# A change to a kernel

A Trainium2 kernel in raw Bass. Each change is traced through the code before it is run; then its result is given, and at the end why.

## The inputs

From the reference program:

~~~python
D_MODEL = 1024
BATCH = 1
SEQ = 256
DEPTH = 1
HEAD_DIM = 64
N_HEADS_A = 8
N_KV_A = 2
GQA_GROUP = N_HEADS_A // N_KV_A
N_HEADS_B = 8
WIDTH_A = N_HEADS_A * HEAD_DIM
WIDTH_B = N_HEADS_B * HEAD_DIM
KV_WIDTH_A = N_KV_A * HEAD_DIM
IN_WIDTH = WIDTH_A + 2 * KV_WIDTH_A + 3 * WIDTH_B
D_FF = 2816
CONV_WIDTH = 3
GRID_W = 64
ROPE_THETA = 10000.0
ROPE_AXIS_DIM = HEAD_DIM // 2
Q_BLOCK = 128
DIL_BLOCK = 64
DILATED_PATTERNS = ((128, 1), (512, 4), (2048, 16))
NORM_EPS = 1e-6
NEG_INF = -1e30
DEPTH_2 = 2
CTX_LEN = 256
ATT_HEADS = 8
ATT_HEAD_DIM = 64
ATT_QK_DIM = ATT_HEADS * 2 * ATT_HEAD_DIM
ATT_V_DIM = ATT_HEADS * 2 * ATT_HEAD_DIM
ROPE_BASE = 10000.0
ROPE_PAIRS = ATT_HEAD_DIM // 4
SSD_D_INNER = 2 * D_MODEL
SSD_HEAD_DIM = 64
SSD_HEADS = SSD_D_INNER // SSD_HEAD_DIM
SSD_GROUPS = 8
SSD_STATE = 128
SSD_CONV = 5
SSD_CHUNK = 128
SSD_CONV_DIM = SSD_D_INNER + 2 * SSD_GROUPS * SSD_STATE
D_FF_2 = 4 * D_MODEL
N_BRANCH = 2
N_MOD = 6
_drawn_inputs = setup_inputs
def setup_inputs(seed=0):
    out = dict(first_inputs(seed))
    for name, value in second_inputs(seed + 1).items():
        if name != "x":
            out[name + "_2"] = value
    return out
def setup_inputs(seed=0):
    import zlib
    import numpy as np
    out = dict(_drawn_inputs(seed))
    spreads = {}
    factors = {'conv_b': 4.52,
     'norm_mix_g_2': 4.553,
     'conv_b_2': 8.0,
     'ssd_d_2': 8.0,
     'ssd_norm_g_2': 7.683,
     'lambda_q1_2': 4.79,
     'lambda_k1_2': 8.0,
     'lambda_q2_2': 8.0,
     'lambda_k2_2': 8.0,
     'attn_subln_g_2': 8.0}
    for name, (base, spread) in spreads.items():
        noise = np.random.default_rng([zlib.crc32(name.encode()), seed]).standard_normal(out[name].shape)
        drawn = base * np.exp(spread * noise) if base else spread * noise
        out[name] = __import__('jax').numpy.asarray(drawn.astype(out[name].dtype))
    for name, factor in factors.items():
        out[name] = (out[name] * factor).astype(out[name].dtype)
    return out
~~~

## The kernel

This version passes the check below. Parts that the changes do not touch are left out, as marked.

~~~python
from contextlib import ExitStack, contextmanager
import numpy as np
import concourse.bass as bass
from concourse import mybir
F32 = mybir.dt.float32
F32R = mybir.dt.float32r
ALU = mybir.AluOpType
ACT = mybir.ActivationFunctionType
AX = mybir.AxisListType
P = 128
SEQ = 256
T = 2 * SEQ
D = 1024
KT = D // P
LT = SEQ // P
# ... lines 16 to 18 left out
D_FF = 2816
FFT = D_FF // P
# ... lines 21 to 27 left out
HID = 4096
HIDT = HID // P
YT = SSD_IN // P
N_MOD = 48
SLOTS = 4
SLAB = 2048
# ... lines 34 to 69 left out
    def skip(self, sem, k=1):
        self.n[sem.name] = self.n.get(sem.name, 0) + k
# ... lines 72 to 76 left out
    def made(self, sem, k=1):
        self.skip(sem, k)
        return sem, k
    def need(self, sem, k=1):
        self.skip(sem, k)
        return sem, self.value(sem)
# ... lines 83 to 96 left out
def two_blocks(nc, a, const, out):
    with ExitStack() as ctx:
# ... lines 99 to 102 left out
        PS = ctx.enter_context(nc.psum_tensor("PS", [P, 8, 512], F32))
        n_const = const.shape[1]
        K = sb("constants", [P, n_const])
# ... lines 106 to 129 left out
        ident, heads, ones, turn1, turn2, t_gt, t_lt, t_le, t_ge = (
            K[:, n * P:(n + 1) * P] for n in range(9))
        at = 9 * P
        cos1, sin1, cos2, sin2 = (K[:, at + n * SEQ:at + (n + 1) * SEQ] for n in range(4))
        at += 4 * SEQ
        far = [K[:, at + 2 * q * SEQ:at + (2 * q + 1) * SEQ] for q in range(LT)]
        times_seen = [K[:, at + (2 * q + 1) * SEQ:at + (2 * q + 2) * SEQ] for q in range(LT)]
        by_cond = K[:, at + 2 * LT * SEQ:at + 2 * LT * SEQ + 2]
        rows, pieces = {}, []
        n_rows = 0
        def vector(name, src):
# ... lines 141 to 143 left out
            while k < n:
                m = min(n - k, P - n_rows % P)
                pieces.append((n_rows // P, n_rows % P, m, src[k:k + m, :]))
# ... lines 147 to 185 left out
        of_group = sb("of_group", [P, TT, 7, GH])
        edec = sb("edec", [P, TT, 192])
# ... lines 188 to 195 stand in the diff
        mod_turned = sem("mod_turned")
        mod_read = sem("mod_read")
        tile_ready = sem("tile_ready")
        act_freed = sem("act_freed")
# ... lines 200 to 206 left out
        squares, mean_sq, rms_ready, scaled, shifted = map(
            sem, ("squares", "mean_sq", "rms_ready", "scaled", "shifted"))
        vec_ready, lam_sum, lam_exp, cond_tanh, cond_ready, mods_ready = map(
            sem, ("vec_ready", "lam_sum", "lam_exp", "cond_tanh", "cond_ready", "mods_ready"))
        head_sq, head_ms, head_rms, head_normed, rot_ready, rot_done = map(
            sem, ("head_sq", "head_ms", "head_rms", "head_normed", "rot_ready", "rot_done"))
        s_ready, max_ready, p_ready, a_ready, t_ready, at_ready, o_ready, o_done = map(
            sem, ("s_ready", "max_ready", "p_ready", "a_ready", "t_ready", "at_ready", "o_ready", "o_done"))
        tok_rms, tok_scaled = map(sem, ("tok_rms", "tok_scaled"))
        conv_mid, conv_done, gate_act = map(sem, ("conv_mid", "conv_done", "gate_act"))
        dt_abs, dt_exp, dt_one, dt_ln, dta_ready, dec_ready, dec_exp = map(
            sem, ("dt_abs", "dt_exp", "dt_one", "dt_ln", "dta_ready", "dec_ready", "dec_exp"))
        conv_tanh, chan_ready, z_tanh = map(sem, ("conv_tanh", "chan_ready", "z_tanh"))
        tok_turned, tok_ready, cb_ready, cb_masked, seg_in, seg_ready, e_ready, dtu_ready, m_ready = map(
            sem, ("tok_turned", "tok_ready", "cb_ready", "cb_masked", "seg_in", "seg_ready", "e_ready",
                  "dtu_ready", "m_ready"))
        xw_ready, xd_ready, st_ready, hin_ready, y_ready, y_done = map(
# ... lines 224 to 227 left out
        lo_ready = sem("lo_ready")
# ... lines 229 to 231 left out
        gated, out_ready, stored = map(sem, ("gated", "out_ready", "stored"))
        slab_loaded, slab_freed, slab_used, first_slab = [], [], [], {}
# ... lines 234 to 250 left out
        raw1 = view(big1, 0, 14, SEQ)
        sq1 = view(big2, 0, 14, SEQ)
        v1 = view(mid_v, 0, LT, 640)
        rot1 = view(big1, 14 * SEQ, 3, 2 * SEQ)
        o1 = view(mid_o, 0, LT, D)
# ... lines 256 to 273 left out
        mix_at = [slabs_at("big2"), slabs_at("big2") + [AT["mid_a"] + SLAB, AT["big1"] + SLAB]]
        gate_at = [slabs_at("big2"), slabs_at("big2") + [AT["big1"] + 2 * SLAB, AT["big1"] + 3 * SLAB]]
        mlp_at = [slabs_at("mid_o"), slabs_at("mid_o", "mid_a")]
# ... lines 277 to 287 left out
        ffn_hi, ffn_lo = view(R, AT["big1"], FFT, SEQ), view(R, AT["big2"] + 8 * SEQ, FFT, SEQ)
        up_at, up_rest_at, down_at = slabs_at("mid_o"), slabs_at("mid_a"), slabs_at("mid_a", "mid_o")
        hid_hi, hid_lo = ([view(R, AT[big], YT, T), view(R, AT[big], HIDT, SEQ)] for big in ("big1", "big2"))
# ... lines 291 to 294 left out
        ctanh = [K[:, at:at + T], ctanh_b[:, :]]
        sz = [view(big1, 7168, TT, GW), view(K, at + 4 * SEQ, TT, GW)]
# ... lines 297 to 311 left out
        def y_chunks(l):
            return range(TT) if l == 0 else range(LT)
# ... lines 314 to 317 left out
        def units2(l):
            return [(h, q) for h in range(HEADS) for q in range(TT if l == 0 else LT)]
        UNITS1 = [(kind, hp, q) for kind in "AB" for hp in range(4) for q in range(LT)]
        @block.sync
        def _(sp):
            c = Counts(sp)
# ... lines 324 to 326 left out
            def booked(freed_at, n=1, used_at=None):
                s = len(done) % SLOTS
                loaded[s] += 16 * n
# ... lines 330 to 338 stand in the diff
                    sp.wait_ge(*done[slab - SLOTS])
            def load(parts, tiles_after):
                s = len(done) % SLOTS
                freed(len(done))
                for dst, src in parts(s):
                    sp.dma_start(dst, src).then_inc(slot_loaded[s], 16)
                booked((tile_ready, total[0] + tiles_after), len(parts(s)))
            def load_mods(ada):
# ... lines 347 to 349 left out
                sp.dma_start(slot(s, KT, 256), ada[:, :, j * 256:(j + 1) * 256]).then_inc(slot_loaded[s], 16)
                mods[0] += 1
                booked((mod_ready, mods[0]))
            def slabs(n, kt, width, src, tiles_done, body=SLOTS, parts=None):
# ... lines 354 to 358 left out
                if turns >= 3:
                    slope = tiles_done(2 * body) - tiles_done(body)
                    s0 = len(done) - body
                    with sp.Fori(1, turns) as i:
                        for q in range(body):
                            s = (s0 + q) % SLOTS
                            sp.wait_ge(tile_ready, i * slope + (total[0] + tiles_done(body + q - SLOTS + 1) - slope))
                            for dst, part in parts(s, i * body + q):
                                sp.dma_start(dst, part).then_inc(slot_loaded[s], 16)
# ... lines 368 to 372 left out
            def slabs_and_mods(n, parts, ada, copied=False):
                def turn(j, i, wait):
                    for q in range(2):
                        for m in range(2):
                            s = (s0 + 2 * q + m) % SLOTS
                            wait(q, m)
                            if m == 0:
                                for dst, src in parts(s, j + q):
                                    sp.dma_start(dst, src).then_inc(slot_loaded[s], 16)
                            else:
                                sp.dma_start(slot(s, KT, 256), ada[:, :, bass.ds(j * 256 + (m0 + q) * 256, 256)])\
# ... lines 384 to 386 left out
                with sp.Fori(1, n // 2) as i:
                    turn(i * 2, i, lambda q, m:
                         sp.wait_ge(split_ready, i * 2 + (q - 1)) if m == 0 and copied else
                         sp.wait_ge(tile_ready, i * 4 + (total[0] + 2 * q - 2)) if m == 0 else
                         sp.wait_ge(mod_ready, i * 2 + (mods[0] + q - 1)))
# ... lines 392 to 397 left out
            def wide(w, c0, n, per=2):
                slabs(n, KT, 256, lambda j: w[:, :, bass.ds(j * 256 + c0, 256)], lambda j: per * j)
            wide(w_in, 0, 2)
            slabs(1, KT, 256, None, lambda j: 2 * j, parts=lambda s, j: [
# ... lines 402 to 418 left out
            for l in range(LAYERS):
# ... lines 420 to 443 left out
                with sp.Fori(1, GROUPS) as g:
                    for q in range(4):
                        s = (s0 + q) % SLOTS
                        sp.wait_ge(tile_ready, g * per_group + (total[0] + after[q] - per_group))
                        for dst, src in group_parts(s, q, g):
                            sp.dma_start(dst, src).then_inc(slot_loaded[s], 16)
# ... lines 450 to 478 left out
            sp.wait_ge(out_ready, 4)
            sp.dma_start(out[0].rearrange("(t p) d -> p t d", p=P), view(big2, 0, LT, D)).then_inc(stored, 16)
            sp.wait_ge(stored, 16)
        @block.tensor
        def _(pe):
# ... lines 484 to 489 left out
            def ring_wait(sem):
                _, v = c.need(sem)
# ... lines 492 to 514 left out
            def mod_slab():
                w = slot(weights(), KT, 256)
                b = 5 + mods[0] % 2
                for k in range(KT):
                    g = slice(32 * (k % 4), 32 * (k % 4) + 32)
                    mm = pe.matmul(PS[g, b, 0:256], cact[:, k, :], w[:, k, :], start=(k < 4), stop=(k >= 4))
                mm.then_inc(*c.made(mod_ready))
                n = mods[0] % (N_MOD // 2)
                mods[0] += 1
                if n or c.i is not None:
                    mod_columns(n - 1)
# ... lines 526 to 583 left out
            def to_tokens(n, width, n_tok, freed, parts=None, hi_at=None):
                ring_begin(freed)
                def work(j, i):
                    if parts:
                        w_hi, w_lo = split_weights(hi_at, None, KT, width, 16)
                        passes = [(parts[0], w_hi), (parts[0], w_lo), (parts[1], w_hi)]
                    else:
                        passes = [(hT, slot(weights(), KT, width))]
                    for t in range(n_tok):
                        b = tile[0] % 4
                        ring_wait(freed)
                        for k in range(KT):
                            for n_pass, (x, w) in enumerate(passes):
                                mm = pe.matmul(PS[:, b, 0:width], x[:, k, t * P:(t + 1) * P], w[:, k, :],
                                               start=(k == 0 and n_pass == 0),
                                               stop=(k == KT - 1 and n_pass == len(passes) - 1))
                        mm.then_inc(*c.made(tile_ready))
                        tile[0] += 1
                bodies(n, SLOTS, work, [(tile_ready, SLOTS * n_tok), (freed, SLOTS * n_tok)]
                       + [(q, 16) for q in slot_loaded] + [(split_ready, SLOTS)] * (parts is not None))
                ring_end(freed)
# ... lines 605 to 621 left out
            pe.wait_ge(const_loaded, 16)
            pe.wait_ge(x_loaded, 32)
# ... lines 624 to 626 left out
            pe.wait_ge(vec_loaded, 16 * (len(pieces) + 8))
# ... lines 628 to 633 left out
            pe.wait_ge(*c.need(scaled, KT))
# ... lines 635 to 641 left out
            to_features(2, lat, SEQ, act_freed)
            to_features(1, lat, SEQ, act_freed, loads=4)
            to_tokens(1, 128, LT, act_freed)
            for n in range(3):
# ... lines 646 to 659 stand in the diff
                    pe.wait_ge(*c.need(head_normed, 8))
                if u >= 3:
                    pe.wait_ge(*c.need(p_ready))
                for e in range(2):
# ... lines 664 to 666 left out
                    mm = pe.matmul(PS[:, 2 * (u % 3) + e, 0:SEQ], raw1[r, tq, q * P:(q + 1) * P], raw1[r, tk, :],
# ... lines 668 to 676 left out
            def outputs1(u):
# ... lines 678 to 682 left out
                for e in range(2):
                    h = 2 * hp + e
                    v0 = HD * (h // 4) if kind == "A" else P + HD * h
                    for t in range(LT):
                        mm = pe.matmul(PS[:, 7, e * HD:(e + 1) * HD],
                                       amatT[:, u % 2, (e * LT + t) * P:(e * LT + t + 1) * P],
                                       v1[:, t, v0:v0 + HD], start=(t == 0), stop=(t == LT - 1))
# ... lines 690 to 702 left out
            pe.wait_ge(*c.need(tok_scaled, 2 * LT))
            turn_begin()
            for f in range(KT):
                turn([o1[:, t, f * P:(f + 1) * P] for t in range(LT)])
            turn_end()
            to_features(4, lambda k: mix1[:, k, :], SEQ, dve_freed)
            stage()
            norm(SEQ)
            pe.wait_ge(*c.need(lo_ready, KT))
            c.skip(scaled, KT)
            pe.wait_ge(*c.need(cond_ready))
            for _ in range(2):
                mod_slab()
            to_features(FFT, lambda k: hm_hi[1][:, k, :], SEQ, dve_freed, loads=2, body=2, with_mods=(0, 1),
                        rest=lambda k: hm_lo[:, k, 0:SEQ], hi_at=up_at, lo_at=up_rest_at)
            mods_end()
            splits[0] = 0
            pe.wait_ge(*c.need(conv_done, FFT))
            to_features(2 * KT, lambda k: ffn_hi[:, k, :], SEQ, dve_freed, kt=FFT // 2, width=P, halves=2,
                        rest=lambda k: ffn_lo[:, k, :], hi_at=down_at)
            stage()
            for l in range(LAYERS):
                norm(T)
                pe.wait_ge(*c.need(shifted, 2 * KT))
                c.skip(scaled, 2 * KT)
                n_half = 2 if l == 0 else 1
                q_cols = n_half * SEQ
                pe.wait_ge(*c.need(lo_ready, KT))
                in_parts = dict(rest=lambda k: h_lo[:, k, 0:q_cols], hi_at=mix_at[l])
                hi = lambda k: h_hi[:, k, 0:q_cols]
                to_features(4, hi, q_cols, act_freed, **in_parts)
                to_features(4, lambda k: h_hi[:, k, :], T, act_freed, rest=lambda k: h_lo[:, k, :], hi_at=mix_at[l])
                for n in range(2 * KT):
                    src = qT[l] if n < KT else kT
                    if n >= 4:
                        pe.wait_ge(*c.need(rot_done))
                    pe.matmul(PS[:, 4 + n % 4, 0:SEQ], turn2, src[:, n % KT, 0:SEQ], start=True, stop=True)\
                        .then_inc(*c.made(rot_ready))
                to_tokens(4, 256, TT, act_freed, parts=(h_hi, h_lo), hi_at=mix_at[l])
                to_features(4, hi, q_cols, act_freed, **in_parts)
                pe.wait_ge(*c.need(rot_done, 4))
                units = units2(l)
                def scores2(u):
                    h, q = units[u]
                    k0, nk = (0, T) if q < LT else (SEQ, SEQ)
# ... lines 748 to 754 left out
                def outputs2(u):
                    h, q = units[u]
                    k0, nt = (0, TT) if q < LT else (LT, LT)
# ... lines 758 to 768 left out
                for u in range(n_u + 1):
                    if u + 2 < n_u:
                        scores2(u + 2)
                    if u < n_u:
                        turn_weights(u, TT if units[u][1] < LT else LT)
# ... lines 774 to 799 left out
                pe.wait_ge(*c.need(lo_ready, KT))
# ... lines 801 to 916 left out
                to_features(4, lambda k: hs_hi[:, k, 0:q_cols], q_cols, act_freed, rest=lambda k: hs_lo[:, k, 0:q_cols],
# ... lines 918 to 920 left out
                pe.wait_ge(*c.need(lo_ready, KT))
                c.skip(gated, KT)
                to_features(4, lambda k: merged_hi[l][:, k, :], q_cols, dve_freed, rest=lambda k: merged_lo[l][:, k, :],
                            hi_at=gate_at[l])
                stage()
                norm(q_cols)
                pe.wait_ge(*c.need(lo_ready, n_half * KT))
                c.skip(scaled, n_half * KT)
                h_parts = dict(rest=lambda k: hm_lo[:, k, 0:q_cols], hi_at=mlp_at[l])
                hid_parts = dict(rest=lambda k: hid_lo[l][:, k, :], hi_at=mlp_at[l])
                h_of, hid_of = lambda k: hm_hi[l][:, k, :], lambda k: hid_hi[l][:, k, :]
                if l == 0:
                    for _ in range(2):
                        mod_slab()
                    for half in range(2):
                        to_features(HIDT // 4, h_of, T, dve_freed, body=2, with_mods=(0, 1), **h_parts)
                        pe.wait_ge(*c.need(lo_ready, YT))
                        to_features(KT, hid_of, T, dve_freed, kt=YT, width=P, body=KT, with_mods=mods_after[half], **hid_parts)
                    mods_end()
                else:
                    to_features(HIDT // 2, h_of, SEQ, dve_freed, **h_parts)
                    pe.wait_ge(*c.need(lo_ready, HIDT))
# ... lines 943 to 945 left out
            pe.wait_ge(*c.need(scaled, KT))
            turn_begin()
            for t in range(LT):
# ... lines 949 to 951 left out
        def _(act):
            c = Counts(act)
            tile, bank4, fences = [0], [0], [0]
            for n, p0, m, src in pieces:
                act.dma_start(vstage[p0:p0 + m, n, :], src).then_inc(vec_loaded, 16)
            for name in ("qa_norm_g", "qb_norm_g", "ka_norm_g", "kb_norm_g"):
                r = rows[name]
                for e in range(2):
                    act.dma_start(vstage[r % P:r % P + 1, r // P, e * HD:(e + 1) * HD],
                                  a[name].rearrange("(a b) -> a b", a=1)).then_inc(vec_loaded, 16)
            n_small = 0
            for l in range(LAYERS):
                for n, name in enumerate(("lambda_q1_2", "lambda_k1_2", "lambda_q2_2", "lambda_k2_2")):
                    act.dma_start(lam_in[:, l, n, :], a[name][l:l + 1, :].broadcast_to([P, HD])).then_inc(small_loaded, 16)
                for n, name in enumerate(("dt_bias_f_2", "dt_bias_b_2", "a_log_f_2", "a_log_b_2", "ssd_d_2")):
                    act.dma_start(head_in[:, l, n * 32:(n + 1) * 32], a[name][l:l + 1, :].broadcast_to([P, 32]))\
                        .then_inc(small_loaded, 16)
# ... lines 969 to 979 left out
            def unload(dst, cols, func=ACT.Copy, scale=1.0):
                b = tile[0] % 4
                tile[0] += 1
                act.wait_ge(*c.need(tile_ready))
                act.activation(dst, PS[:, b:b + 1, 0:cols], func, scale=scale).then_inc(*c.made(act_freed))
            def unloads(n, dst, cols, func=ACT.Copy, scale=1.0):
                with c.loop(n // 4, [(tile_ready, 4), (act_freed, 4)]) as i:
                    for j in range(4):
                        unload(dst(i * 4 + j), cols, func, scale)
# ... lines 989 to 991 left out
            def round_slab(slabs, n, at, size=SLAB):
                if n >= len(slabs):
                    return
                act.wait_ge(*slab_loaded[slabs[n]])
                if n >= len(at):
                    act.wait_ge(*slab_used[slabs[n - len(at)]])
                round_part(n, at, slabs[n], size)
# ... lines 999 to 1017 left out
            act.wait_ge(small_loaded, 16 * n_small)
# ... lines 1019 to 1025 left out
            c.skip(scaled, KT)
            def unload_head(j):
# ... lines 1028 to 1031 left out
                act.activation(raw1[:, j, :], PS[:, b, 0:SEQ], ACT.Copy).then_inc(*c.made(act_freed))
# ... lines 1033 to 1038 left out
            for t in range(LT):
                unload(v1[:, t:t + 1, 0:P], P)
            for n in range(3):
                head_roots(n)
# ... lines 1043 to 1053 stand in the diff
                    act.wait_ge(*c.need(a_ready))
                for e in range(2):
                    src = PS[:, 2 * (u % 3) + e, 0:SEQ] if UNITS1[u][0] == "A" else atmp[:, u % 2, e * SEQ:(e + 1) * SEQ]
# ... lines 1057 to 1074 left out
            for t in range(LT):
# ... lines 1076 to 1081 left out
            c.skip(tok_scaled, 2 * LT)
            for f in range(KT):
                turned_to(mix1[:, f, :], SEQ, col("outa_norm_g", f) if f < 4 else col("outb_norm_g", f - 4))
# ... lines 1085 to 1098 stand in the diff
                for e in range(2):
                    b = (tile0 + 2 * j + e) % 4
                    act.wait_ge(*c.need(tile_ready))
# ... lines 1102 to 1109 left out
            for j in range(2):
                taps(j, 0, lambda: round_slab(ups, 2 + j, up_at), first=True)
            turns = FFT // 2 - 2
            with c.loop(turns, [(tile_ready, 4), (conv_mid, 4), (dve_freed, 4), (gate_act, 2), (conv_done, 2),
                                (round_ready, 2)]) as i:
                def round_later(j):
                    (loaded, now), (_, later) = (slab_loaded[ups[4 + j + n]] for n in (0, 2))
                    act.wait_ge(loaded, i * (later - now) + now)
                    round_part(j, up_at, ups[4 + j])
# ... lines 1119 to 1122 left out
            down_words = FFT // 2 * P
            for n in range(len(downs)):
                round_slab(downs, n, down_at, down_words)
            c.skip(conv_done, 2)
            tile[0] += 2 * FFT
# ... lines 1128 to 1130 left out
            for l in range(LAYERS):
                halves = 2 if l == 0 else 1
                q_cols = halves * SEQ
# ... lines 1134 to 1139 stand in the diff
                        h = hT[:, k, e * SEQ:(e + 1) * SEQ]
                        act.activation(h, h, ACT.Identity, bias=mod[:, k, e:e + 1]).then_inc(*c.made(shifted))
                    act.wait_ge(*c.sofar(shifted))
                    act.activation(h_hi[:, k, :], hT[:, k, :], ACT.Copy).then_inc(*c.made(hi_ready))
                if l == 0:
                    unloads(KT, lambda j: qT[l][:, bass.ds(j, 1), :], T, scale=HD ** -0.5)
                    unloads(KT, lambda j: kT[:, bass.ds(j, 1), :], T)
                    with c.loop(4, [(tile_ready, 4), (act_freed, 4)]) as i:
                        for t in range(TT):
# ... lines 1149 to 1158 stand in the diff
                            round_slab(slabs, 3 + j // 2, mix_at[l])
                    for j in range(KT):
                        unload(kT[:, j:j + 1, :], T)
                        if j % 2:
                            round_slab(slabs, 7 + j // 2, mix_at[l])
                    for n in range(4):
                        for t in range(TT):
                            unload(v2[:, t:t + 1, n * 256:(n + 1) * 256], 256)
                        round_slab(slabs, 11 + n, mix_at[l])
                    round_slab(slabs, 15, mix_at[l])
                    for j in range(KT):
                        unload(merged[l][:, j:j + 1, :], SEQ, ACT.Tanh, 0.5)
                units = units2(l)
                def exp2(u):
                    h, q = units[u]
                    nk = T if q < LT else SEQ
# ... lines 1175 to 1188 left out
                for u in range(n_u + 4):
                    if u < n_u:
                        exp2(u)
                    if 1 <= u <= n_u:
                        weightsT(u - 1, T if units[u - 1][1] < LT else SEQ)
# ... lines 1194 to 1200 left out
                if l:
                    for n in range(16, 20):
                        round_slab(slabs, n, mix_at[l])
# ... lines 1204 to 1231 left out
                def conv(g, p, j):
# ... lines 1233 to 1237 left out
                    _, used = c.need(chan_ready)
# ... lines 1239 to 1316 left out
                s0 = first_slab["gs", l]
                slabs = range(s0, s0 + 16)
                if l == 0:
                    unloads(KT, lambda j: gs[:, bass.ds(j, 1), :], T, ACT.Tanh, 0.5)
                else:
                    for n in range(3):
                        round_slab(slabs, n, gate_at[l])
                    for j in range(KT):
                        unload(gs[:, j:j + 1, 0:SEQ], SEQ, ACT.Tanh, 0.5)
                        if j % 2:
                            round_slab(slabs, 3 + j // 2, gate_at[l])
                act.dma_start(merged[l], aside(merged_aside, q_cols)).then_inc(*c.made(taken_back, 16))
                passed(KT)
                for k in range(KT):
                    if l:
                        round_slab(slabs, 7 + k, gate_at[l])
                    act.wait_ge(*c.need(gated))
                    act.activation(merged_hi[l][:, k, :], merged[l][:, k, :], ACT.Copy).then_inc(*c.made(hi_ready))
                if l:
                    round_slab(slabs, 15, gate_at[l])
                passed(KT)
# ... lines 1338 to 1343 stand in the diff
                        act.wait_ge(*c.need(scaled))
                        act.activation(hm_hi[l][:, k, r], hT[:, k, r], ACT.Identity, bias=mod[:, 24 + k, e:e + 1])\
                            .then_inc(*c.made(hi_ready))
                c.skip(lo_ready, 3 * KT + halves * KT)
                def square(n, i, first):
                    act.wait_ge(*c.need(dve_freed))
                    if not first:
                        act.wait_ge(*c.need(lo_ready))
# ... lines 1352 to 1354 left out
                if l == 0:
                    for half in range(2):
                        for n in range(YT):
                            square(n, n, n < 2)
                        c.skip(lo_ready, 2)
# ... lines 1360 to 1369 stand in the diff
                            round_slab(slabs, 3 + n // 2, mlp_at[l])
                    for n in range(3 + HIDT // 2, HIDT):
                        round_slab(slabs, n, mlp_at[l])
                    c.skip(lo_ready, 2)
                    passed(HIDT + KT)
# ... lines 1375 to 1377 left out
            c.skip(scaled, KT)
            res = view(big2, 0, LT, D)
            for t in range(LT):
# ... lines 1381 to 1388 left out
        def _(dve):
# ... lines 1390 to 1397 left out
            def step(ins):
                return ins.then_inc(*c.made(dve_step))
            def bc(ap, n, axis=2):
                return ap.unsqueeze(2).broadcast_to([P, ap.shape[1], n])
            def bc_mid(ap, n):
                return ap.unsqueeze(1).broadcast_to([P, n, ap.shape[1]])
            def norm(gain, cols):
# ... lines 1405 to 1407 left out
                for k in range(KT):
                    for e in range(-(-cols // SEQ)):
                        r = slice(e * SEQ, (e + 1) * SEQ)
                        dve.scalar_tensor_tensor(out=hT[:, k, r], in0=xT[:, k, r], scalar=gain(k, e), in1=rstd[:, r],
                                                 op0=ALU.mult, op1=ALU.mult).then_inc(*c.made(scaled))
# ... lines 1413 to 1427 left out
            def rest_of(lo, x, hi):
                dve.wait_ge(*c.need(hi_ready))
                dve.tensor_tensor(lo, x, hi, ALU.subtract).then_inc(*c.made(lo_ready))
            mods = [0]
            def copy_mods(j):
                n = mods[0] % (N_MOD // 2)
                mods[0] += 1
                dve.wait_ge(*c.need(mod_ready))
                dve.tensor_copy(mod_rows[:, n % 2, :], PS[:, 5 + n % 2, 0:256]).then_inc(*c.made(mod_copied))
                if n or c.i is not None:
                    copy_columns(j - 1)
# ... lines 1439 to 1443 left out
            dve.wait_ge(small_loaded, 16 * 9 * LAYERS)
# ... lines 1445 to 1473 left out
            step(dve.tensor_scalar(q_gain, q_gain, HD ** -0.5, None, ALU.mult))
            stage()
# ... lines 1476 to 1497 stand in the diff
                dve.wait_ge(*c.need(s_ready))
                if kind == "A":
# ... lines 1500 to 1550 left out
            for t in range(LT):
                for e in range(2):
                    h = o1[:, t, e * 512:(e + 1) * 512]
                    dve.tensor_scalar(h, h, stat[:, 144 + 2 * t + e:145 + 2 * t + e], None, ALU.mult).then_inc(*c.made(tok_scaled))
            for k in range(KT):
                b = next_tile()
                dve.tensor_tensor(xT[:, k, 0:SEQ], xT[:, k, 0:SEQ], PS[:, b, 0:SEQ], ALU.add).then_inc(*c.made(dve_freed))
            stage()
            norm(lambda k, e: col("norm2_g", k), SEQ)
            for k in range(KT):
                rest_of(hm_lo[:, k, 0:SEQ], hT[:, k, 0:SEQ], hm_hi[1][:, k, :])
            for j in range(2):
                copy_mods(j)
            tile0 = tile[0]
            with c.loop(FFT // 2, [(tile_ready, 4), (conv_mid, 4), (dve_step, 8), (dve_freed, 4), (gate_act, 2), (conv_done, 2),
                                   (mod_ready, 2), (mod_copied, 2), (mod_turned, 2), (mod_read, 2)]) as i:
                for j in range(2):
                    for e in range(2):
                        b = (tile0 + 2 * j + e) % 4
# ... lines 1570 to 1587 left out
                    copy_mods(i * 2 + (2 + j))
            mods[0] = N_MOD // 2
            copy_columns(N_MOD // 2 - 1)
            tile[0] += 2 * FFT
# ... lines 1592 to 1595 left out
            for l in range(LAYERS):
# ... lines 1597 to 1613 left out
                for n in range(2 * KT):
                    h = (qT[l] if n < KT else kT)[:, n % KT, 0:SEQ]
                    dve.wait_ge(*c.need(rot_ready))
                    if n >= 2:
                        settle(rot_done)
# ... lines 1619 to 1621 left out
                    dve.tensor_tensor(h, h, rot2[:, n % 2, :], ALU.add).then_inc(*c.made(rot_done))
# ... lines 1623 to 1625 left out
                def max2(u):
                    nk = T if units[u][1] < LT else SEQ
# ... lines 1628 to 1671 left out
                dve.wait_ge(act_freed, act_total(l, 1))
# ... lines 1673 to 1698 left out
                dve.tensor_tensor(dta[:, :, :], dt[:, :, :], bc_mid(neg_a[:, l, :], TT), ALU.mult).then_inc(*c.made(dta_ready))
# ... lines 1700 to 1740 left out
                def masks():
# ... lines 1742 to 1744 left out
                    dve.tensor_tensor(cb_up[:, 0:ny, :], cbp, bc_mid(t_ge, ny), ALU.mult).then_inc(*c.made(cb_masked))
# ... lines 1746 to 1838 left out
                dve.wait_ge(act_freed, act_total(l, 2))
# ... lines 1840 to 1852 left out
                next_mods = iter(range(N_MOD // 2))
                def add_gated(gate_of, with_mods=()):
                    for k in range(KT):
# ... lines 1856 to 1862 left out
                        if k in with_mods:
                            copy_mods(next(next_mods))
                add_gated(lambda k, e: hgate[:, k, e:e + 1])
                stage()
                norm(lambda k, e: amlp[:, k, e:e + 1], q_cols)
                for k in range(KT):
                    for e in range(halves):
                        r = slice(e * SEQ, (e + 1) * SEQ)
                        dve.wait_ge(*c.need(hi_ready))
                        dve.scalar_tensor_tensor(out=hm_lo[:, k, r], in0=hT[:, k, r], scalar=mod[:, 24 + k, e:e + 1],
                                                 in1=hm_hi[l][:, k, r], op0=ALU.add, op1=ALU.subtract)\
                            .then_inc(*c.made(lo_ready))
                def hidden(n):
                    b = next_tile()
                    dve.tensor_scalar(relu[l][:, n % 2, :], PS[:, b, 0:q_cols], 0.0, None, ALU.max).then_inc(*c.made(dve_freed))
                    if l == 0 and n % 2:
                        copy_mods(next(next_mods))
                    rest_of(hid_lo[l][:, n, :], relu2[l][:, n % 2, :], hid_hi[l][:, n, :])
                if l == 0:
                    for _ in range(2):
                        copy_mods(next(next_mods))
                    for half in range(2):
                        for n in range(YT):
                            hidden(n)
                        add_gated(lambda k, e: mod[:, 40 + k, e:e + 1], mods_after[half])
                        settle(dve_freed)
                    copy_columns(N_MOD // 2 - 1)
                else:
                    for n in range(HIDT):
# ... lines 1892 to 1896 left out
        def _(pool):
# ... lines 1898 to 1903 left out
            def bc_mid(ap, n):
                return ap.unsqueeze(1).broadcast_to([P, n, ap.shape[1]])
# ... lines 1906 to 1910 left out
            def rests(slabs, at, body=SLOTS, size=SLAB, lo_at=None):
                with c.loop(len(slabs) // body, [(round_ready, body), (split_ready, body)]):
                    for q in range(body):
                        s = slabs[q] % SLOTS
# ... lines 1915 to 1918 left out
            def split(slabs, hi_at):
                def one(q, i, slope, free_slope):
                    s, n = slabs[q] % SLOTS, len(split_slabs)
                    loaded, at = slab_loaded[slabs[q]]
# ... lines 1923 to 1930 left out
                    split_slabs.append(slabs[q])
                body, turns = 4, len(slabs) // 4
                for q in range(body):
                    one(q, 0, 0, 0)
                if turns >= 2:
                    moved = [(slab_loaded[slabs[q + body]][1] - slab_loaded[slabs[q]][1],
                              slab_used[slabs[q + body]][1] - slab_used[slabs[q]][1]) for q in range(body)]
# ... lines 1938 to 1940 left out
                    split_slabs.extend(slabs[2 * body:])
            stage()
            stage()
            rests(range(first_slab["up"], first_slab["up"] + 2 * FFT, 2), up_at, body=2, lo_at=up_rest_at)
            rests(range(first_slab["down"], first_slab["down"] + 2 * KT), down_at, size=FFT // 2 * P)
# ... lines 1946 to 2055 left out
def kernel(**inputs):
# ... lines 2057 to 2066 left out
    const = nc.dram_tensor("in_shape_constants_dram", table.shape, F32, kind="ExternalInput").ap()
# ... lines 2068 to 2071 left out
~~~

## The check

Each version is built for the chip and then run in the instruction-level simulator with its race detector on. The run must end, and the outputs must be finite and agree with the reference within bounds. A version can fail by a data race, a semaphore race, a deadlock, NaN or inf, wrong values, a read of memory that it has not written, or a refusal by the build. The simulator fills memory that was never written with NaN and refuses most reads of bytes that still belong to an earlier tile. The race detector takes semaphore waits and drains, with what follows from them, as order. Queue order serves between TensorE's matmuls and transposes, except in the row-tile case below; on another engine it does not order a compute instruction's write after an earlier compute instruction's read, whatever the distance. It also counts as data races, when nothing orders them, two engines on one PSUM bank and 32-partition quadrant, reads included; two matmuls from different row tiles of one tiling mode into one bank and quadrant; and two Pool instructions in which different Q7 cores both read or both write the same 16 partitions, the cores being counted from each operand's start partition. A wait on an engine's compute instruction covers its earlier compute instructions. Most reads of SBUF or PSUM bytes last written under another tensor's name are refused, padding included.

## Change 1, to the kernel above

~~~diff
--- before.py
+++ after.py
@@ -188,8 +188,8 @@
         rms = ctanh_b[:, :]
         rstd = by_head[:, :, :].rearrange("p t n -> p (t n)")[:, 0:T]
         xin = view(mid_o, 0, TT, D)
-        const_loaded, x_loaded, vec_loaded, small_loaded = map(
-            sem, ("const_loaded", "x_loaded", "vec_loaded", "small_loaded"))
+        const_loaded, tables_loaded, x_loaded, vec_loaded, small_loaded = map(
+            sem, ("const_loaded", "tables_loaded", "x_loaded", "vec_loaded", "small_loaded"))
         slot_loaded = [sem(f"slot_loaded{s}") for s in range(SLOTS)]
         mod_ready = sem("mod_ready")
         mod_copied = sem("mod_copied")
@@ -330,9 +330,11 @@
                 slab_loaded.append((slot_loaded[s], loaded[s]))
                 done.append(freed_at)
                 slab_used.append(used_at or freed_at)
-            sp.dma_start(K[:, :], const).then_inc(const_loaded, 16)
+            sp.dma_start(K[:, 0:3 * P], const[:, 0:3 * P]).then_inc(const_loaded, 16)
             sp.dma_start(xin[:, 0:LT, :], a["x"][0].rearrange("(t p) d -> p t d", p=P)).then_inc(x_loaded, 16)
             sp.dma_start(xin[:, LT:TT, :], a["ctx_2"][0].rearrange("(t p) d -> p t d", p=P)).then_inc(x_loaded, 16)
+            sp.wait_ge(vec_loaded, 16 * (len(pieces) + 8))
+            sp.dma_start(K[:, 3 * P:], const[:, 3 * P:]).then_inc(tables_loaded, 16)
             mods = [0]
             def freed(slab):
                 if slab >= SLOTS:
@@ -646,14 +648,16 @@
                 head_squares(n)
             to_features(4, lat, SEQ, act_freed)
             head_squares(3)
-            to_tokens(2, 256, LT, act_freed)
+            pe.wait_ge(tables_loaded, 16)
+            pe.wait_ge(*c.need(head_normed, 6))
+            for n in range(3):
+                pe.matmul(PS[:, 4 + n, :], turn1, raw1[:, 2 * n:2 * n + 2, :], start=True, stop=True).then_inc(*c.made(rot_ready))
+            to_tokens(1, 256, LT, act_freed)
+            pe.wait_ge(*c.need(rot_done, 3))
             for n in range(4, 7):
                 head_squares(n)
+            to_tokens(1, 256, LT, act_freed)
             c.skip(head_rms, 4)
-            pe.wait_ge(*c.need(head_normed, 6))
-            for n in range(3):
-                pe.matmul(PS[:, n, :], turn1, raw1[:, 2 * n:2 * n + 2, :], start=True, stop=True).then_inc(*c.made(rot_ready))
-            pe.wait_ge(*c.need(rot_done, 3))
             def scores1(u):
                 kind, hp, q = UNITS1[u]
                 if u == UNITS1.index(("B", 0, 0)):
@@ -1043,11 +1047,12 @@
             for j in range(6, 14):
                 unload_head(j)
             head_roots(3)
-            for n in range(2):
-                for t in range(LT):
-                    unload(v1[:, t:t + 1, P + n * 256:P + (n + 1) * 256], 256)
+            for t in range(LT):
+                unload(v1[:, t:t + 1, P:P + 256], 256)
             for n in range(4, 7):
                 head_roots(n)
+            for t in range(LT):
+                unload(v1[:, t:t + 1, P + 256:P + 512], 256)
             def exp1(u):
                 act.wait_ge(*c.need(max_ready))
                 if u >= 2:
@@ -1085,14 +1090,14 @@
             passed(KT)
             stage()
             norm(SEQ)
+            ups = range(first_slab["up"], first_slab["up"] + 2 * FFT, 2)
+            downs = range(first_slab["down"], first_slab["down"] + 2 * KT)
+            for n in range(2):
+                round_slab(ups, n, up_at)
             for k in range(KT):
                 act.wait_ge(*c.need(scaled))
                 act.activation(hm_hi[1][:, k, :], hT[:, k, 0:SEQ], ACT.Copy).then_inc(*c.made(hi_ready))
             c.skip(lo_ready, KT)
-            ups = range(first_slab["up"], first_slab["up"] + 2 * FFT, 2)
-            downs = range(first_slab["down"], first_slab["down"] + 2 * KT)
-            for n in range(2):
-                round_slab(ups, n, up_at)
             c.skip(dve_freed, KT)
             tile0 = tile[0]
             def taps(j, at, ahead=None, first=False):
@@ -1134,6 +1139,11 @@
                 ny = len(y_chunks(l))
                 norm(T)
                 act.wait_ge(*c.need(mods_ready))
+                s0 = first_slab["q", l]
+                slabs = range(s0, s0 + 20)
+                if l:
+                    for n in range(2):
+                        round_slab(slabs, n, mix_at[l])
                 for k in range(KT):
                     for e in range(2):
                         act.wait_ge(*c.need(scaled))
@@ -1149,10 +1159,7 @@
                             unload(v2[:, t:t + 1, bass.ds(i * 256, 256)], 256)
                     unloads(KT, lambda j: merged[l][:, bass.ds(j, 1), :], T, ACT.Tanh, 0.5)
                 else:
-                    s0 = first_slab["q", l]
-                    slabs = range(s0, s0 + 20)
-                    for n in range(3):
-                        round_slab(slabs, n, mix_at[l])
+                    round_slab(slabs, 2, mix_at[l])
                     for j in range(KT):
                         unload(qT[l][:, j:j + 1, :], SEQ, scale=HD ** -0.5)
                         if j % 2:
@@ -1338,6 +1345,11 @@
                 c.skip(dve_freed, 2 * KT)
                 stage()
                 norm(q_cols)
+                s0 = first_slab["mlp", l]
+                slabs = range(s0, s0 + HIDT)
+                if l:
+                    for n in range(2):
+                        round_slab(slabs, n, mlp_at[l])
                 for k in range(KT):
                     for e in range(halves):
                         r = slice(e * SEQ, (e + 1) * SEQ)
@@ -1360,10 +1372,7 @@
                         passed(YT + KT)
                         c.skip(dve_freed, KT)
                 else:
-                    s0 = first_slab["mlp", l]
-                    slabs = range(s0, s0 + HIDT)
-                    for n in range(3):
-                        round_slab(slabs, n, mlp_at[l])
+                    round_slab(slabs, 2, mlp_at[l])
                     for n in range(HIDT):
                         square(n, n, n < 2)
                         if n % 2:
@@ -1476,22 +1485,27 @@
             norm(lambda k, e: col("norm1_g", k), SEQ)
             passed(20)
             gains = ["qa_norm_g"] * 4 + ["ka_norm_g"] * 2 + ["qb_norm_g"] * 4 + ["kb_norm_g"] * 4
-            for n in range(7):
+            def norm_heads(n):
                 dve.wait_ge(*c.need(head_rms))
                 step(dve.reciprocal(sq1[:, 2 * n:2 * n + 2, :], sq1[:, 2 * n:2 * n + 2, :]))
                 settle()
                 for j in (2 * n, 2 * n + 1):
                     dve.scalar_tensor_tensor(out=raw1[:, j, :], in0=raw1[:, j, :], scalar=col(gains[j]), in1=sq1[:, j, :],
                                              op0=ALU.mult, op1=ALU.mult).then_inc(*c.made(head_normed))
+            for n in range(3):
+                norm_heads(n)
             settle(head_normed)
+            dve.wait_ge(tables_loaded, 16)
             for n in range(3):
                 dve.wait_ge(*c.need(rot_ready))
                 t2 = rot1[:, n, :].rearrange("p (a b) -> p a b", a=2)
                 src = raw1[:, 2 * n:2 * n + 2, :]
-                step(dve.tensor_tensor(t2, PS[:, n, :].rearrange("p (a b) -> p a b", a=2), bc_mid(sin1, 2), ALU.mult))
+                step(dve.tensor_tensor(t2, PS[:, 4 + n, :].rearrange("p (a b) -> p a b", a=2), bc_mid(sin1, 2), ALU.mult))
                 step(dve.tensor_tensor(src, src, bc_mid(cos1, 2), ALU.mult))
                 settle()
                 dve.tensor_tensor(src, src, t2, ALU.add).then_inc(*c.made(rot_done))
+            for n in range(3, 7):
+                norm_heads(n)
             n_u = len(UNITS1)
             def max1(u):
                 kind, hp, q = UNITS1[u]
~~~

### Trace

1. The hunks in order.
 - New semaphore `tables_loaded`.
 - SP loads `K[:, 0:3*P]` under `const_loaded`. After a wait on `vec_loaded` it loads `K[:, 3*P:]` under `tables_loaded`.
 - PE moves the three `turn1` matmuls from banks 0..2 to banks 4..6, ahead of the 256-wide V tiles. `to_tokens(2, 256)` becomes two calls with `head_squares(4..6)` between them.
 - ACT unloads V columns in two parts around `head_roots(4..6)`.
 - ACT rounds `ups` 0 and 1 into `up_at` before the `hm_hi` loop.
 - ACT, l=1: rounds slabs 0 and 1 into `mix_at[1]` before the shift loop, slab 2 after.
 - ACT, l=1: the same for `mlp_at[1]`.
 - DVE splits head norms into 0..2, rotation from `PS[:, 4 + n, :]`, then 3..6.

2. Can SP stall at `vec_loaded`? ACT's first instructions are its DMAs: `len(pieces)` plus 4 names × 2 halves = `len(pieces) + 8`, each +16. SP's target is `16 * (len(pieces) + 8)`, the full count, also PE's target. ACT waits on nothing before issuing them, so SP proceeds. The slabs follow later in SP order, but no wait points back.

3. Who reads `K` past column 384 early? `ident, heads, ones` are blocks 0..2, exactly the first load. `turn1` is block 3, and PE has `pe.wait_ge(tables_loaded, 16)` before it. `sin1`/`cos1` come after DVE's own wait. `far`, `times_seen`, `turn2`, the `t_*` masks and `by_cond` belong to later work. What PE runs after its wait is covered, and what depends on `rot_ready` or on DVE's later increments is covered too. An early hidden reader of `by_cond` cannot be excluded, though visible modulation matmuls begin only after the first block's attention. The two DMAs write disjoint columns, and 16 is the full completion count of each.

4. Which banks do head squares hold when `turn1` writes 4..6? The body is left out. PE runs seven and then does `c.skip(head_rms, 4)`, so three of the seven consumed a `head_rms` count. That fits a four-bank ring in which n=4..6 wait for roots 0..2. Since the V tiles use `tile[0] % 4`, banks 0..3, the ring is 4..7: squares 0..2 in 4..6, square 3 in 7. PE waits for six `head_normed`; DVE produced these after `head_rms` 1..3, so ACT has read banks 4..6. `head_roots(3)` reads bank 7 while PE writes 4..6: no conflict.

5. Does `head_squares(4)` overwrite rotation data? `pe.wait_ge(*c.need(rot_done, 3))` precedes it. The third `rot_done` is the add, after the step that read bank 6 and its `settle()`. Banks 4..6 are free. The first `to_tokens(1, 256)` touches only 0..3 while DVE reads 4..6. This closes.

6. Is there a cycle? PE: squares 3, wait normed 6, turns, V part 0, wait `rot_done` 3, squares 4..6, V part 1. ACT: roots 0..2, heads 6..13, roots 3, two unloads, roots 4..6, two unloads. DVE: norms 0..2 (roots 0..2), rotation, norms 3..6 (roots 3..6). Each wait names something earlier in another queue that does not depend on the waiter. Roots 4..6 need squares 4..6, which need rotation, which needs only roots 0..2, the turns and the tables. No cycle. V tiles still number four, matched by four unloads in the same t order, so the slab counts in `tile_ready` stay.

7. Formerly `rot_done` came after all seven norms, so it also covered ACT's reads of banks 4..6 for roots 4..6. Now it does not. Does `scores1(2)`, writing banks 4 and 5, race with roots 4 and 5? The second `to_tokens` follows squares 6, and ACT's matching unloads follow `head_roots(6)`. The question is whether `ring_end` waits for all `act_freed`; its body is left out. In the version before, PE wrote banks 0..2 after `to_tokens(2, 256)` and `head_squares(4..6)`, with `head_rms` 1..3 and `head_normed` 6 the waits known here. Neither covers ACT's V unloads of those banks, since they follow `head_roots(3)`. That version passes a race detector, so `ring_end` must hold the drain. A wait on the last unload covers roots 4..6, freeing banks 4, 5, 6 and 7 for scores, weight turns and outputs. This closes by inference.

8. DVE data hazards: `settle(head_normed)` now stands after six increments, before rotation rereads `raw1[0:6]`. Norms 3..6 write `raw1[6:14]`, disjoint from the rotated rows, and `rot1` starts at 14·256. PE reads the B heads after `need(head_normed, 8)`, total 14. A-unit scores read rows 0..5, ordered by `rot_done`. The last `sq1` reads are no longer followed by a settle. ACT's later writes come behind `max_ready`, a later DVE increment, and B-unit work on DVE comes behind `s_ready`, which follows the 14. No visible write meets an open read.

9. Early rounding of `ups`. ACT waits `slab_loaded`. The first four slabs of that stream (two up, two modulation) reuse slots of the four output-projection slabs, freed by PE's tiles before `norm(SEQ)`. So the load does not depend on the `hm_hi` loop that ACT now delays. Is `mid_o` free? `o1` was turned by PE before the projection, and ACT consumed those turned tiles. Pool may now write rests into `mid_a` earlier, but it waits `round_ready`, behind ACT's norm. What changed is only that DVE's `scaled` pass may still run: it reads `xT`, gain and `rstd` (`by_head`) and writes `hT`, none named in `mid_o` or `mid_a`.

10. l=1, `mix_at[1]` slabs 0 and 1 lie in `big2`. The last use is layer 0's `hid_lo`, read by PE before its norm matmuls, whose result ACT's norm needs. `hT` cannot share these bytes: the older order rounded them while DVE's `rest_of` could still read `hT`, with no printed wait on it. For `mlp_at[1]`, slabs 0 and 1 lie in `mid_o`, whose earlier uses end before the norm. In both, 0 and 1 are below the number of places, so no `slab_used` wait is skipped. The rounding order 0, 1, 2, ... is unchanged, so Pool's `round_ready` counts keep their meaning.

11. ACT now looks up `first_slab["q", l]` and `first_slab["mlp", l]` for l=0 too. The assignments are in left-out SP lines. `first_slab["gs", l]` was already looked up for both layers. A missing key would stop the build, but nothing printed shows one. The `slabs` name is set before each use and reset for "gs" and "mlp" as before.

12. No fault is established. The riskiest access is `scores1(2)` into banks 4 and 5 after roots 4 and 5, closed by the second `to_tokens(1, 256, LT, act_freed)` with its drain and by ACT's unloads placed after `head_roots`. The remaining doubt is in hidden lines: early readers of the table half of `K`, and the l=0 keys. The forecast is a pass.

Verdict before the run: it passes the check (chance of passing: 86 in 100).

### Result

The version deadlocked.

~~~text
DeadlockException: Deadlock detected!
simulate(): machine quiescent with 28 timeline(s) still parked — deadlock:
  core 0 I-10966: parked on SemWait { wait: SyncWait { sync_type: semaphore, id: 107, ant_name: Some("slot_loaded2"), wait_mode: sem_ge_imm, wait_value: Some(144), wait_reg: None }, receive_overhead_ns: 8 }
  core 0 I-1331: parked on SemWait { wait: SyncWait { sync_type: semaphore, id: 180, ant_name: Some("lo_ready"), wait_mode: sem_ge_imm, wait_value: Some(8), wait_reg: None }, receive_overhead_ns: 12 }
  core 0 I-14061: parked on SemWait { wait: SyncWait { sync_type: semaphore, id: 179, ant_name: Some("hi_ready"), wait_mode: sem_ge_imm, wait_value: Some(1), wait_reg: None }, receive_overhead_ns: 7 }
[cut]
~~~

## Trying a fix

The cut message names no engines. `slot_loaded2` at 144 matches ACT's moved `round_slab(ups, 1, up_at)`; `hi_ready` 1 is DVE's first `rest_of`, `lo_ready` 8 is PE's wait. Step 9 omits the two modulation slabs that PE consumes before the first `up` slab. By PE's calls, 14 slabs come first; modulation takes 14 and 15, `up` 16 and 18. Slab 18 uses slot 2, whose DMAs are likely 4+1+1+1+2 = 9, hence 144. SP needs slab 14 freed by `mod_ready` 1, but PE's first `mod_slab()` follows `lo_ready` 8, which needs ACT's later `hi_ready`: a cycle. Slab 1 must be rounded after the `hm_hi` loop; slab 0 reuses projection slab 12 and stays early. Both `l=1` moves follow ordinary slabs consumed before the norm, so they stay.

~~~diff
--- before.py
+++ after.py
@@ -1093,6 +1093,5 @@
             ups = range(first_slab["up"], first_slab["up"] + 2 * FFT, 2)
             downs = range(first_slab["down"], first_slab["down"] + 2 * KT)
-            for n in range(2):
-                round_slab(ups, n, up_at)
+            round_slab(ups, 0, up_at)
             for k in range(KT):
                 act.wait_ge(*c.need(scaled))
@@ -1101,4 +1100,5 @@
             c.skip(dve_freed, KT)
             tile0 = tile[0]
+            round_slab(ups, 1, up_at)
             def taps(j, at, ahead=None, first=False):
                 for e in range(2):
~~~

ACT now issues all eight `hi_ready` increments before it waits for slab 1, so DVE, PE's `lo_ready` wait, `mod_slab()` and SP's reload can follow in turn. Rounding order 0, 1, 2 and every count stay the same. The deadlock may have hidden a later fault: the early roundings at `l=1` into `big2` and `mid_o` rest on left-out views. Slab 0 of `ups` depends only on projection tiles, which precede the norm. A pass is likely. Chance of passing: 84 in 100.

The patched version passed the check.

The run confirms that the cycle is gone; the patched version was not run on a chip. SP's own wait is not in the part of the message shown, and SP's order of slabs here stands in left-out lines: the numbering comes from PE's calls, and the value 144 and the pass agree with it. It cures the fault and gives up only the early rounding of up slab 1. The `l=1` roundings passed here, not alone. "Both `l=1` moves follow ordinary slabs" is unproven for the first: layer 0's last call has `with_mods=mods_after[half]`. What serves is that PE takes all earlier slabs before the norm. No further place needs mending.

## Why change 1 failed

The deciding rule comes from the code: `freed` makes SP wait for the release of the slab `SLOTS` places earlier, and a modulation slab is booked with `mod_ready`. A load may therefore depend on work of another kind than the stream it belongs to. Before the change both roundings stood after the `hm_hi` loop, so nothing that PE needed for that release was queued behind them. The Trainium skill's page on debugging hangs names unsatisfiable semaphore waits as a cause, so a chip would hang too.

The trace in hindsight. Step 9 went wrong: "The first four slabs of that stream (two up, two modulation) reuse slots of the four output-projection slabs". It assumed plain alternation from the start. The first four are three modulation slabs and one up slab, and up 1 is the fifth. PE's printed `for _ in range(2): mod_slab()` before `to_features(FFT, ...)` was enough to show it. The conclusion that the load "does not depend on the `hm_hi` loop" holds for up 0 only.

Step 6 searched for a cycle only around the heads. Steps 7 and 10 inferred what left-out, unchanged lines do from the earlier version's pass or order; nothing in the two runs contradicts those inferences. Step 12 ranked a PSUM access as riskiest and missed the moved waits. The patched version's pass showed no second fault.

To carry over. When a wait for a prefetched slab moves ahead of an engine's other work, number the slabs in the order the consumer takes them, modulation slabs included. Then follow the slab that last held the slot to see whether its release depends on the work now delayed. Do the same for every slab that SP loads before it, because SP's waits stand in one queue.
